# A change to a kernel

A Trainium2 kernel in raw Bass. Each change is traced through the code before it is run; then its result is given, and at the end why.

## The inputs

From the reference program:

~~~python
D_MODEL = 1024
BATCH = 1
SEQ = 1024
DEPTH = 1
DEC_BATCH = 8
DEC_SEQ = 4
PAST_LEN = 8192
PAGE_SIZE = 128
D_RG = D_MODEL
RG_BLOCKS = 8
RG_BLOCK_W = D_RG // RG_BLOCKS
RG_C = 8.0
CONV_W = 4
D_SSD = D_MODEL
SSD_HEAD_DIM = 64
SSD_HEADS = D_SSD // SSD_HEAD_DIM
SSD_GROUPS = 2
SSD_STATE = 128
SSD_CHUNK = 128
D_SSD_CONV = D_SSD + 2 * SSD_GROUPS * SSD_STATE
D_XA = D_MODEL
MEM_HEADS = 4
MEM_HEAD_DIM = D_XA // MEM_HEADS
N_MEM = 256
D_MIX = D_RG + D_SSD + D_XA
IN_SIZES = (D_RG, D_RG, D_SSD_CONV, D_SSD, SSD_HEADS, D_XA, D_XA)
D_IN = sum(IN_SIZES)
DEEPNORM_ALPHA = (2 * DEPTH) ** 0.25
DEEPNORM_BETA = (8 * DEPTH) ** -0.25
LN_EPS = 1e-5
RMS_EPS = 1e-5
kernel_name = 'hymba_style_rglru_ssd_memxattn_step'
~~~

The reference program's inputs, by name, type and shape:

~~~text
x_prompt: float32 [1, 1024, 1024]
x_sample: float32 [8, 4, 1024]
mem_prompt: float32 [1, 256, 1024]
state_rg_conv: float32 [1, 8, 3, 1024]
state_rg_h: float32 [1, 8, 1024]
state_ssd_conv: float32 [1, 8, 3, 1536]
state_ssd_h: float32 [1, 8, 16, 64, 128]
cache_mem_k: float32 [1, 8, 256, 4, 256]
cache_mem_v: float32 [1, 8, 256, 4, 256]
w_in: float32 [1, 1024, 6672]
rg_conv_w: float32 [1, 4, 1024]
rg_conv_b: float32 [1, 1024]
w_rg_a: float32 [1, 8, 128, 128]
b_rg_a: float32 [1, 1024]
w_rg_i: float32 [1, 8, 128, 128]
b_rg_i: float32 [1, 1024]
rg_lambda: float32 [1, 1024]
ssd_conv_w: float32 [1, 4, 1536]
ssd_conv_b: float32 [1, 1536]
ssd_dt_bias: float32 [1, 16]
ssd_a_log: float32 [1, 16]
ssd_d: float32 [1, 16]
ssd_norm_g: float32 [1, 1024]
w_mem_k: float32 [1, 1024, 1024]
w_mem_v: float32 [1, 1024, 1024]
w_out: float32 [1, 3072, 1024]
ln_g: float32 [1, 1024]
ln_b: float32 [1, 1024]
~~~

## The kernel

This version passes the check below. Parts that the changes do not touch are left out, as marked.

~~~python
from contextlib import ExitStack
import concourse.bass as bass
from concourse import mybir
import numpy as np
F32 = mybir.dt.float32
F32R = mybir.dt.float32r
ALU = mybir.AluOpType
ACT = mybir.ActivationFunctionType
AX = mybir.AxisListType
P = 128
D = 1024
NT = D // P
SEQ, NB, DS = 1024, 8, 4
ST = NB * DS
T = SEQ + ST
# ... lines 16 to 21 left out
NG, HG, HD, NS = 2, 8, 64, 128
NH = NG * HG
Q = 128
NC = SEQ // Q
# ... lines 26 to 32 left out
STEPS = 2 * NC + NG
# ... lines 34 to 59 left out
IN_SHAPES = dict(
# ... lines 61 to 64 left out
    c_ident=(P, P), c_mask=(P, P), c_smask=(ST, ST), c_sel=(P, NH), c_keep=(NH, Q + ST), c_batch=(3 * ST, NB),
# ... lines 66 to 73 left out
        self.eng, self.sem, self.n = eng, sem, 0
# ... lines 75 to 83 left out
def hybrid_step(nc, A, O):
    with ExitStack() as top:
        def sem(name):
            return top.enter_context(nc.semaphore(name))
# ... lines 88 to 102 left out
        mix = sb(top, "mix", [P, NT, T])
# ... lines 104 to 110 left out
        bank = top.enter_context(nc.psum_tensor("bank", [P, 8, 512], F32))
        scratch = nc.dram_tensor("partial", [P, NT, T], F32, kind="Internal").ap()
        acum_rows = nc.dram_tensor("acum_rows", [2, NH, SEQ], F32, kind="Internal").ap()
        s_cp = sb(top, "s_cp", [P, NT, 2])
        z_0s = sb(top, "z_0s", [P, ST])
# ... lines 116 to 121 left out
        s_acs = sb(cg, "s_acs", [P, T], F32R)
# ... lines 123 to 126 left out
        s_bat = sb(cg, "s_bat", [3 * ST, NB])
        s_maskr = sb(cg, "s_maskr", [P, P], F32R)
        s_smaskr = sb(cg, "s_smaskr", [ST, ST], F32R)
# ... lines 130 to 150 left out
        with ExitStack() as c:
# ... lines 152 to 154 left out
            d_keep = sb(c, "d_keep", [NH, Q + ST])
# ... lines 156 to 161 left out
            d_c2 = sb(c, "d_c2", [ST, ST])
# ... lines 163 to 166 left out
        with ExitStack() as cs:
# ... lines 168 to 171 left out
            k_EA = sb(cs, "k_EA", [P, 2, 4, Q])
            k_sk = sb(cs, "k_sk", [P, 2, 4, Q])
            k_bt = sb(cs, "k_bt", [P, 2, Q])
            e_EA = sb(cs, "e_EA", [P, NG, 4, ST])
            e_bt = sb(cs, "e_bt", [ST, NG, NS])
            k_n = sb(cs, "k_n", [P, NG, 2, 4 * Q], F32R)
            bc = sb(cs, "bc", [P, 4, T])
            with ExitStack() as c:
                c_edge = sb(c, "c_edge", [P, XBC, 27])
                c_xpad = sb(c, "c_xpad", [P, PADW + 1])
                k_nr = sb(c, "k_nr", [P, NG, 2, 4 * Q])
            k_L = sb(cs, "k_L", [P, 2, HG, Q])
            k_xs = sb(cs, "k_xs", [P, 2, HG, HD])
            k_xd = sb(cs, "k_xd", [P, 2, HG, HD])
            e_bm = sb(cs, "e_bm", [3 * ST, 2, NS], F32R)
            e_y = sb(cs, "e_y", [P, 2, 4, DS])
        e_h = wraw[:, 0:2, :]
        e_xd = wraw[0:ST, 2, :].rearrange("p (g h d) -> p g h d", g=NG, h=HG)
        free = (U_Z + AHEAD) % SLOTS
        e_xd3 = whi[0:3 * ST, free, :].rearrange("p (g c) -> p g c", g=NG)
        e_bt3 = wlo[0:3 * ST, free, 0:NG * NS].rearrange("p (g n) -> p g n", g=NG)
        cg.close()
        with ExitStack() as cx:
# ... lines 195 to 208 left out
            with ExitStack() as c:
                a_pt = sb(c, "a_pt", [P, NT, Q])
                x_pad = sb(c, "x_pad", [P, NT * T - 4 * D - NT * Q])
                b_q = sb(c, "b_q", [P, NT, NB * (ST + DS)])
# ... lines 213 to 220 left out
                b_g = sb(c, "b_g", [P, NT, ST])
# ... lines 222 to 227 left out
        hi_done = sem("hi_done")
        lo_done = sem("lo_done")
        lo_dve = sem("lo_dve")
        proj_ready = sem("proj_ready")
        proj_evac = sem("proj_evac")
        gate_tanh = sem("gate_tanh")
        gate_used = sem("gate_used")
        gate_mixed = sem("gate_mixed")
        phase_done = sem("phase_done")
        act_step, dve_step = sem("act_step"), sem("dve_step")
        sp_dve, sp_act = sem("sp_dve"), sem("sp_act")
        ident_in, ident_r = sem("ident_in"), sem("ident_r")
        x_in = [sem(f"x_in{i}") for i in range(NT)]
        x_hi, x_lo = sem("x_hi"), sem("x_lo")
        stored = sem("stored")
        rpar_in, rpar_ready = sem("rpar_in"), sem("rpar_ready")
        rw_in = [sem("rw_in0"), sem("rw_in1")]
        rg_conv = sem("rg_conv")
        rg_gates, rg_tanh = sem("rg_gates"), sem("rg_tanh")
        rg_decay = sem("rg_decay")
        rg_s, rg_root = sem("rg_s"), sem("rg_root")
        mix_hi, mix_lo = sem("mix_hi"), sem("mix_lo")
        out_ready, out_added = sem("out_ready"), sem("out_added")
        part_in = [sem(f"part_in{i}") for i in range(PARTS)]
        part_out = [sem(f"part_out{i}") for i in range(PARTS)]
        res_in, y_out = [sem(f"res_in{i}") for i in range(len(LN_COLS))], sem("y_out")
        const_set, d_zero = sem("const_set"), sem("d_zero")
        dw_in, d_in = sem("dw_in"), sem("d_in")
        d_hi, d_lo = sem("d_hi"), sem("d_lo")
        d_acum_ready, d_last, d_exp = sem("d_acum_ready"), sem("d_last"), sem("d_exp")
        d_diag, d_bcast, d_free = sem("d_diag"), sem("d_bcast"), sem("d_free")
        d_rows, d_decay, d_turned = sem("d_rows"), sem("d_decay"), sem("d_turned")
# ... lines 260 to 266 stand in the diff
        d_low, rows_out, chunk_in, k_fill, k_rows = sem("d_low"), sem("rows_out"), sem("chunk_in"), sem("k_fill"), sem("k_rows")
        k_btc, k_skip, k_out = sem("k_btc"), sem("k_skip"), sem("k_out")
        e_yd, e_ya = sem("e_yd"), sem("e_ya")
        k_xt, k_m = sem("k_xt"), sem("k_m")
        k_yd, k_hd = sem("k_yd"), sem("k_hd")
        k_dec, k_hm = sem("k_dec"), sem("k_hm")
        e_hi, e_lo = sem("e_hi"), sem("e_lo")
        e_b, e_hm = sem("e_b"), sem("e_hm")
        e_st, e_hd = sem("e_st"), sem("e_hd")
        hs_in = [sem(f"hs_in{i}") for i in range(2)]
        hs_out = [sem(f"hs_out{i}") for i in range(2)]
        z_sqd, z_ssd, z_last, z_gated, z0_evac = sem("z_sqd"), sem("z_ssd"), sem("z_last"), sem("z_gated"), sem("z0_evac")
        z_sum, z_std, z_g = sem("z_sum"), sem("z_std"), sem("z_g")
        ln_in, ln_acc, ln_mean = sem("ln_in"), sem("ln_acc"), sem("ln_mean")
        ln_off, ln_sqd, ln_sq = sem("ln_off"), sem("ln_sqd"), sem("ln_sq")
        ln_var, ln_std, ln_norm, ln_y = sem("ln_var"), sem("ln_std"), sem("ln_norm"), sem("ln_y")
        m_in, m_hid, m_lod, kt_ready, kt_evac = sem("m_in"), sem("m_hid"), sem("m_lod"), sem("kt_ready"), sem("kt_evac")
        v_unit, v_evac = sem("v_unit"), sem("v_evac")
        a_s, a_m, a_e, a_n, a_t, a_te, a_o, a_od = (
            sem("scores_ready"), sem("max_ready"), sem("exp_ready"), sem("probs_ready"), sem("probs_turned"),
            sem("turned_evac"), sem("attn_ready"), sem("attn_evac"))
        b_in = [sem("b_in0"), sem("b_in1")]
        b_q_ready, b_used, b_m, b_e, b_n, b_t, b_te = (sem("b_q_ready"), sem("b_used"), sem("b_m"), sem("b_e"),
                                                       sem("b_n"), sem("b_t"), sem("b_te"))
        b_out, b_ot = sem("b_out"), sem("b_ot")
        def z_unit(k):
            return U_Z if k == 0 else U_Z + 3 * k - 2
        def memory_unit(i):
            return U_Z + 3 * (i // 2) + 2 + i % 2 if i < 2 * NT - 2 else U_OSSD - 2 * NT + i
        def unit_used(n):
            for first, s in ((U_ORG, 0), (U_OSSD, 1), (U_OXA, 2)):
                if first <= n < first + 8:
# ... lines 299 to 332 left out
        def ln_pieces(i):
            each = NT // LN_PIECES[i]
            return [(sum(LN_PIECES[:i]) + p, slice(each * p, each * p + each)) for p in range(LN_PIECES[i])]
        def pair(u):
            return slice(2 * (u % 2), 2 * (u % 2) + 2), 3 + u % 2, 7 if u % 2 else 2, u % 2
        def gate_bank(c, w):
            return w if c == 1 else 6 + w
        def third(n):
            ob, c = n // 3 % NT, n % 3
            return slice(CW * c, CW * c + CW), ob
        def conv_parts(k):
            return (slice(0, CV),) if k < XBC - 1 else (slice(0, 2 * CW), slice(2 * CW, CV))
        def step_decays(e):
            L = k_L[:, e % 2]
            return L if e >= 2 else L[0:ST].rearrange("p h i -> p (h i)")[:, 0:HG * ST].rearrange("p (h i) -> p h i", h=HG)
        def step_shape(e):
            return (ST, NC) if e < 2 else (Q, (e - 2) // 2)
        block = top.enter_context(nc.Block())
        @block.sync
        def _(sp):
# ... lines 353 to 359 left out
            sp.dma_start(mix[:, 0, :], A["xT"][:, 0, :]).then_inc(x_in[0], 16)
            load_units(1)
            for k in range(1, NT):
                sp.dma_start(mix[:, k, :], A["xT"][:, k, :]).then_inc(x_in[k], 16)
# ... lines 364 to 368 left out
            for dst, src in ((d_w[:], A["w_dt"].rearrange("p k h -> p (k h)")), (d_hp[:, 0:2], A["head_par"]),
                             (s_cp[:], A["chan_par"]), (s_bat[:], A["c_batch"]), (c_par[:], A["ssd_par"]),
# ... lines 371 to 388 left out
            for part in range(2):
                sp.dma_start(acum_rows[part], s_acs[32 * part:32 * part + NH, 0:SEQ].bitcast(F32)).then_inc(rows_out, 16)
# ... lines 391 to 393 left out
            for part in range(2):
                for a in range(2):
                    r = 64 + 2 * NC * part + NC * a
                    for g in range(NG):
                        rows = acum_rows[part, HG * g + a:HG * g + HG:2, :].rearrange("t (c i) -> c t i", i=Q)
                        sp.dma_start(k_nr[r:r + NC, g, a, :].rearrange("c (t i) -> c t i", i=Q),
# ... lines 400 to 418 left out
            sp.wait_ge(k_seg, STEPS)
# ... lines 420 to 453 left out
        def _(pool):
            def lo_units(a, b):
                for n in range(a, b):
                    if n in lo_by_dve:
                        continue
# ... lines 459 to 463 left out
            nc.gpsimd.memset(s_acs[:].bitcast(F32), 0.0).then_inc(const_set, 1)
# ... lines 465 to 468 left out
            gtt = nc.gpsimd.tensor_tensor
            def decayed_x(e):
                q, tt = step_shape(e)
                g = e % 2
                pool.wait_ge(k_xt, e + 1)
                if e >= 4:
                    pool.wait_ge(k_st, e - 3)
                gtt(k_xd[:, g] if e >= 2 else e_xd[:, g], k_xs[0:q, g],
                    s_tok[0:q, tt, 32 + HG * g:32 + HG * g + HG].unsqueeze(2).to_broadcast([q, HG, HD]),
                    ALU.mult).then_inc(k_dec, 1)
            def decay_state(h, col, g, done):
                hv = h.rearrange("p (h d) -> p h d", h=HG)
                gtt(hv, hv, s_dec[:, col, HG * g:HG * g + HG].unsqueeze(2).to_broadcast([P, HG, HD]),
                    ALU.mult).then_inc(done, 1)
            def decay_prompt_state(e):
                g = e % 2
                pool.wait_ge(k_y, e + 1)
                pool.wait_ge(*((k_hd, e - 3) if e >= 4 else (k_zero, 1)))
                decay_state(k_h[:, 512 * g:512 * g + 512], (e - 2) // 2, g, k_hm)
            def add_sample_y(e):
                b, g = (e - 2) // 2, e % 2
                pool.wait_ge(e_yd, e - 1)
                if b == 0:
                    pool.wait_ge(k_yd, g + 1)
                y = mix[:, 4 * g:4 * g + 4, SEQ + DS * b:SEQ + DS * (b + 1)]
                gtt(y, y, e_y[:, e % 2], ALU.add).then_inc(e_ya, 1)
            def add_skip(e):
                g, tt = e % 2, (e - 2) // 2
                pool.wait_ge(k_skip, e - 1)
                pool.wait_ge(k_yd, e + 1)
                gtt(mix[:, 4 * g:4 * g + 4, tt * P:tt * P + Q], k_EA[:, e % 2], k_sk[:, e % 2], ALU.add).then_inc(k_out, 1)
# ... lines 500 to 514 stand in the diff
                decayed_x(e)
                if e >= 2:
# ... lines 517 to 522 stand in the diff
            for k in range(NT):
                lo_units(U_Z + 3 * k + 1 if k else U_Z + AHEAD, U_Z + 3 * k + (2 if k else 4))
                if k % 4 and k < NT - 1:
                    pool.wait_ge(z_sqd, k + 1)
                    if k % 4 > 1:
                        pool.wait_ge(z_ssd, k - 1 - k // 4)
                    nc.gpsimd.tensor_tensor(z_ss[:, k // 4, :], z_ss[:, k // 4, :], z_sq[:], ALU.add).then_inc(z_ssd, 1)
                if k:
                    lo_units(U_Z + 3 * k + 2, U_Z + 3 * k + 4)
            lo_units(U_OSSD + 1, UNITS)
            for i, (c0, w) in enumerate(LN_COLS):
                for ob in range(1, NT - (i == LN_LAST)):
                    pool.wait_ge(out_added, 6 * NT + NT * i + ob + 1)
                    if ob > 1:
                        pool.wait_ge(ln_acc, (NT - 1) * i + ob - 1)
                    gtt(o_acc[:, i, 0:w], o_acc[:, i, 0:w] if ob > 1 else o_res[:, 0, c0:c0 + w], o_res[:, ob, c0:c0 + w],
                        ALU.add).then_inc(ln_acc, 1)
        @block.tensor
        def _(pe):
            mm = nc.tensor.matmul
            def split_product(out, lh, ll, rh, rl, first, last):
                mm(out, lh, rh, start=first, stop=False)
                mm(out, lh, rl, start=False, stop=False)
                return mm(out, ll, rh, start=False, stop=last)
            def project(j, wh, wl, m, bank_free, beside=lambda i: None):
                def product(c, k):
                    cols = slice(CW * c, CW * c + CW)
                    return split_product(bank[0:m, 3 * (j % 2) + c, 0:CW], wh[:, k * m:(k + 1) * m],
                                         wl[:, k * m:(k + 1) * m], xh[:, k, cols], xl[:, k, cols],
                                         k == 0, k == NT - 1)
                if j == J_RG:
                    thirds = [(bank[:, c, 0:CW], slice(CW * c, CW * c + CW)) for c in range(3)]
                    pe.wait_ge(hi_done, 1)
                    for k in range(NT):
                        w = slice(k * P, (k + 1) * P)
                        pe.wait_ge(x_hi, k + 1)
                        for out, cols in thirds:
                            mm(out, wh[:, w], xh[:, k, cols], start=k == 0, stop=False)
                        pe.wait_ge(x_lo, k + 1)
                        for out, cols in thirds:
                            mm(out, wh[:, w], xl[:, k, cols], start=False, stop=False)
                        if k == 0:
                            pe.wait_ge(*split_ready(0))
                        for out, cols in thirds:
                            last = mm(out, wl[:, w], xh[:, k, cols], start=False, stop=k == NT - 1)
# ... lines 568 to 592 left out
            def out_project(s, base, wide, first_free, after_step=lambda n: None):
                def product(ob, c, k):
                    cols, w, u = slice(CW * c, CW * c + CW), slice(k * P, (k + 1) * P), (base + ob) % SLOTS
# ... lines 596 to 621 left out
            def out_normalised(turn_samples):
                def product(i, ob, k):
                    n, (c0, w), wc = NT * i + ob, LN_COLS[i], slice(k * P, (k + 1) * P)
# ... lines 625 to 640 left out
                def sums(i):
                    w = LN_COLS[i][1]
                    pe.wait_ge(ln_acc, (NT - 1) * i + NT - 1)
                    mm(bank[:, 6, 0:w], ones[:], o_acc[:, i, 0:w], start=True, stop=True).then_inc(ln_mean, 1)
                def squares(i):
                    w = LN_COLS[i][1]
                    pe.wait_ge(ln_sq, i + 1)
                    mm(bank[:, 7, 0:w], ones[:], o_sq[:, 0, 0:w], start=True, stop=True).then_inc(ln_var, 1)
# ... lines 649 to 665 left out
                mm(bank[:, 6, 0:w], ones[:], o_acc[:, LN_LAST, 0:w], start=True, stop=False)
                pe.wait_ge(out_added, 6 * NT + NT * len(LN_COLS))
                mm(bank[:, 6, 0:w], ones[:], o_res[:, NT - 1, c0:c0 + w], start=False, stop=True).then_inc(ln_mean, 1)
                for n, obs in ln_pieces(LN_LAST):
                    pe.wait_ge(ln_sqd, n + 1)
                    for ob in range(obs.start, obs.stop):
                        last = mm(bank[:, 7, 0:w], ones[:], o_sq[:, ob, 0:w], start=ob == 0, stop=ob == NT - 1)
                last.then_inc(ln_var, 1)
            pe.wait_ge(const_set, 1)
            for i in range(WARM):
                mm(bank[:, 7, 0:P], ones[:], ones[:], start=True, stop=True)
            for i in range(NT):
# ... lines 678 to 689 left out
                for c in range(3):
                    cols = slice(K1 + c * (CV // 3), K1 + (c + 1) * (CV // 3))
                    for w in range(2):
# ... lines 693 to 696 left out
                        mm(bank[:, gate_bank(c, w), 0:CV // 3], r_w[:, i % 2, w * P:(w + 1) * P], r_u[:, cols],
# ... lines 698 to 701 left out
            for c in range(3):
                for k in range(NT):
                    for x in (xh, xl):
                        last = mm(bank[0:48, 3 * (J_DT % 2) + c, 0:CW], d_ws[:, k, :], x[:, k, CW * c:CW * c + CW],
# ... lines 706 to 708 left out
            def ssd_prelude(n):
                if n == D_BCAST:
                    pe.wait_ge(d_diag, 1)
                    mm(bank[:, 7, 0:16 * NH], d_ones, d_lw[:, 0:16 * NH],
# ... lines 713 to 722 left out
                pe.wait_ge(*((proj_evac, 3 * NT + c + 1) if ob else (gate_used, 3 * (NT - 1) + c + 1)))
            out_project(0, U_ORG, 2, after_recurrence, ssd_prelude)
            leave_phase(pe)
            project_all(J_XBC, U_XBC, XBC, proj_evac, 3 * (NT + 1), "O0", lambda b: bank_added(0, b))
            leave_phase(pe)
            def before_scan(e):
                q, tt = step_shape(e)
                g = e % 2
                tk = slice(tt * P, tt * P + q)
                mask = s_maskr if e >= 2 else s_smaskr
                if e == 0:
                    pe.wait_ge(proj_evac, 3 * (NT + 1 + XBC))
                    pe.wait_ge(c_out, XBC - 1)
                else:
                    pe.wait_ge(k_m, e)
                if e >= 3:
                    pe.wait_ge(k_btc, e - 2)
                if e == 1:
                    enter_after(pe, "C")
                if e == 2:
                    pe.wait_ge(k_rows, 1)
                b = (e - 2) // 2
                if e >= 2:
                    pe.wait_ge(hs_in[b % 2], 16 * (b // 2 + 1))
                for t in range(4):
                    nc.tensor.transpose(bank[0:q, 0, t * P:(t + 1) * P], mix[:, 4 * g + t, tk], ident[:])
                    if e >= 2:
                        mm(bank[:, 1, 2 * P + t * DS:2 * P + (t + 1) * DS],
                           e_h[:, b % 2, 512 * g + t * P:512 * g + (t + 1) * P],
                           bc[:, 2 + g, SEQ + DS * b:SEQ + DS * (b + 1)], start=True, stop=True)
                nc.tensor.transpose(bank[0:q, 1, 0:P], bc[:, g, tk], ident[:])
# ... lines 754 to 765 stand in the diff
                        continue
                    for h in range(hn):
                        mm(bank[0:q, 2 + b, h * q:(h + 1) * q], s_sel[:, h0 + h, 0:1].to_broadcast([P, q]),
                           s_acs[:, tk], start=(h == 0), stop=False, skip_group_check=True)
                    mm(o, s_acs[:, tk], s_nsel[:, h0:h0 + hn].unsqueeze(2).to_broadcast([P, hn, q]),
                       start=False, stop=False, skip_group_check=True)
                    last = mm(o, identr[0:q, 0:q], mask[0:q, 0:q].unsqueeze(1).to_broadcast([q, hn, q]),
                              start=False, stop=True, skip_group_check=True)
                last.then_inc(k_seg, 1)
                if e:
                    pe.wait_ge(k_ea, e)
                for t in range(4):
                    h = HG * g + 2 * t
                    last = mm(bank[:, 7, t * q:(t + 1) * q], s_sel[:, h:h + 2, :].rearrange("p a d -> p (a d)"),
                              s_acs[:, tk], start=True, stop=True)
                last.then_inc(k_bcast, 1)
                if e >= 2:
                    pe.wait_ge(e_b, e - 1)
                    if e >= 3:
                        pe.wait_ge(*((k_hd, e - 3) if e >= 4 else (e_hd, 1)))
                    mm(bank[:, 6, :], e_bm[:, e % 2, :], e_xd3[:, g, :], start=True, stop=True).then_inc(e_st, 1)
            def finish_step(e):
                q, tt = step_shape(e)
                g = e % 2
                if e:
                    pe.wait_ge(k_yd, e)
                else:
                    pe.wait_ge(z0_evac, 3)
                if e >= 2:
                    pe.wait_ge(*((k_hd, e - 3) if e >= 4 else (k_zero, 1)))
                    for t in range(4):
                        mm(bank[:, 4, t * Q:(t + 1) * Q], k_h[:, (4 * g + t) * P:(4 * g + t + 1) * P],
                           bc[:, 2 + g, tt * P:tt * P + Q], start=True, stop=True)
                pe.wait_ge(k_m, e + 1)
                decayed = step_decays(e)
                for h in range(HG):
                    r = HD * (h % 2)
                    last = mm(bank[r:r + HD, 5, (h // 2) * q:(h // 2 + 1) * q], k_xs[0:q, g, h, :],
# ... lines 804 to 806 left out
                if e >= 2:
                    pe.wait_ge(k_dec, e + 1)
                    pe.wait_ge(k_btc, e - 1)
                    pe.wait_ge(*((e_hd, e) if e < STEPS - 1 else (k_hd, e - 2)))
                    mm(bank[:, 6, :], k_bt[:, g, :], k_xd[:, g].rearrange("p h d -> p (h d)"),
# ... lines 812 to 814 left out
            for e in range(1, STEPS):
                before_scan(e)
                finish_step(e - 1)
            finish_step(STEPS - 1)
# ... lines 819 to 829 left out
            def memory_values(half, j, n):
                if j == 0:
                    pe.wait_ge(*((v_evac, 1) if half else (kt_evac, NT)))
                for mt in range(2):
                    for k in (2 * j, 2 * j + 1):
                        wc = slice((k % 2) * 512, (k % 2) * 512 + 512)
# ... lines 836 to 839 left out
            def square_sums(g, thirds=range(3)):
                pe.wait_ge(const_set, 1)
                pe.wait_ge(gate_used, 3 * NT + (12 if g == 0 else 21))
                for c in thirds:
                    pe.wait_ge(*((z_last, c + 1) if g else (z_ssd, 3)))
                    mm(bank[:, 3 * ((J_Z + 5 + 3 * g) % 2) + c, 0:CW], ones[:], z_ss[:, g, CW * c:CW * c + CW],
                       start=True, stop=True).then_inc(z_sum, 1)
            for k in range(1, NT):
                def bank_free(c):
                    if k == 1:
                        pe.wait_ge(*((k_xt, STEPS), (k_m, STEPS), (k_exp, STEPS))[c])
# ... lines 851 to 853 left out
                    if k == 2 and c == 0:
                        pe.wait_ge(k_yd, STEPS)
# ... lines 856 to 887 left out
            def attend(u):
# ... lines 889 to 892 left out
                for j in range(4):
                    i = 2 * heads.start + j
                    for m in range(2):
                        last = mm(bank[:, bk, j * P:(j + 1) * P], vm[:, m, i * P:(i + 1) * P],
                                  a_pt[:, 2 * (i // 2) + m, :], start=(m == 0), stop=(m == 1))
                last.then_inc(a_o, 1)
            def scores(u):
# ... lines 900 to 902 left out
                for j in range(2):
                    h = heads.start + j
                    for d in range(2):
                        last = mm(bank[:, bk, j * NM:(j + 1) * NM],
                                  mix[:, 2 * h + d, t * P:(t + 1) * P], kT[:, 2 * h + d, :], start=(d == 0), stop=(d == 1))
                last.then_inc(a_s, 1)
            def sample_scores(b, d):
# ... lines 910 to 912 left out
                for h in range(MH):
                    i = 2 * h + d
                    last = mm(bank[h * ST:(h + 1) * ST, 6, 0:NM], b_q[:, i, b * ST:(b + 1) * ST],
                              b_kv[:, b % 2, i * NM:(i + 1) * NM], start=(b == 0 and d == 0),
                              stop=(b == NB - 1 and d == 1), skip_group_check=True)
# ... lines 918 to 927 left out
            def sample_values(b):
                n = NB + b
                pe.wait_ge(b_in[n % 2], 16 * (n // 2 + 1))
                for m in range(2):
                    for h in range(MH):
                        last = mm(bank[h * ST:(h + 1) * ST, 6, 0:MD], b_q[:, m * MH + h, b * ST:(b + 1) * ST],
                                  b_kv[:, n % 2, m * D + h * MD:m * D + (h + 1) * MD], start=(b == 0 and m == 0),
                                  stop=(b == NB - 1 and m == 1), skip_group_check=True)
# ... lines 936 to 963 left out
        def _(act):
# ... lines 965 to 967 left out
            def hi_units(upto):
                for n in range(his[0], min(upto, UNITS)):
# ... lines 970 to 972 left out
                    fn(hi_of(n), wraw[:, n % RAW, :], ACT.Copy).then_inc(hi_done, 1)
                his[0] = max(his[0], min(upto, UNITS))
            def evac(j, c, dst):
                act.wait_ge(proj_ready, 3 * j + c + 1)
                fn(dst[:, CW * c:CW * c + CW], bank[:, 3 * (j % 2) + c, 0:CW], ACT.Copy).then_inc(proj_evac, 1)
            def evac_padded(j, c, dst):
                act.wait_ge(proj_ready, 3 * j + c + 1)
                src = bank[:, 3 * (j % 2) + c, 0:CW]
                if c < 2:
                    fn(dst[:, K1 + CW * c:K1 + CW * c + CW], src, ACT.Copy).then_inc(proj_evac, 1)
                else:
                    fn(dst[:, K1 + CW * c:K1 + SEQ], src[:, 0:LP], ACT.Copy)
                    fn(padded_samples(dst)[:, :, K1:], src[:, LP:CW].rearrange("p (b i) -> p b i", i=DS),
                       ACT.Copy).then_inc(proj_evac, 1)
            def gate_thirds(j, dst):
                for c in range(3):
                    act.wait_ge(proj_ready, 3 * j + c + 1)
                    fn(dst[:, CW * c:CW * c + CW], bank[:, 3 * (j % 2) + c, 0:CW], ACT.Tanh, scale=0.5).then_inc(gate_tanh, 1)
# ... lines 991 to 996 left out
            def mix_hi_part(s, k, cols=slice(0, T)):
                fn(o_mh[s][:, mix_tile(s, k), cols], mix[:, k, cols], ACT.Copy).then_inc(mix_hi, 1)
# ... lines 999 to 1020 left out
            for k in range(NT):
                act.wait_ge(x_in[k], 16)
                fn(xh[:, k, :], mix[:, k, :], ACT.Copy).then_inc(x_hi, 1)
# ... lines 1024 to 1026 left out
            for i in range(NT):
# ... lines 1028 to 1031 left out
                if i == 0:
# ... lines 1033 to 1036 left out
                    own.did(fn(d_ws[:, :, NH:2 * NH], dw, ACT.Copy, scale=0.0))
                    fn(d_ws[:, :, 0:NH], dw, ACT.Copy).then_inc(d_hi, 1)
                    act.wait_ge(ident_in, 16)
                    fn(identr[:], ident[:], ACT.Copy).then_inc(ident_r, 1)
# ... lines 1041 to 1048 left out
                for c in range(3):
                    cols = slice(K1 + c * (CV // 3), K1 + (c + 1) * (CV // 3))
                    for w, dst in ((0, r_th), (1, r_v)):
                        act.wait_ge(rg_gates, 6 * i + 2 * c + w + 1)
                        fn(dst[:, cols], bank[:, gate_bank(c, w), 0:CV // 3], ACT.Tanh, scale=0.5,
# ... lines 1054 to 1056 left out
                cols = slice(K1, K1 + CV)
                cp = r_der[:, 0, i:i + 1]
                own.did(fn(r_a[:, cols], r_th[:, cols], ACT.Exp, scale=cp, bias=cp))
                fn(r_t[:, cols], r_th[:, cols], ACT.Tanh, scale=cp, bias=cp).then_inc(rg_decay, 1)
# ... lines 1061 to 1064 left out
                fn(r_xpad[:, cols], r_t[:, cols], ACT.Sqrt, scale=-0.25).then_inc(rg_root, 1)
            act.wait_ge(dw_in, 96)
            act.wait_ge(const_set, 3)
            for c in range(3):
                act.wait_ge(proj_ready, 3 * J_DT + c + 1)
                fn(d_raw[0:NH, CW * c:CW * c + CW], bank[0:NH, 3 * (J_DT % 2) + c, 0:CW], ACT.Copy)
                fn(d_raw[32:48, CW * c:CW * c + CW], bank[32:48, 3 * (J_DT % 2) + c, 0:CW], ACT.Copy).then_inc(proj_evac, 1)
            end_phase(act, "R")
            def ssd_prelude(q):
                if q == -1:
                    act.wait_ge(d_zero, 1)
                    own.did(fn(d_ts[0:NH, :], d_raw[0:NH, :], ACT.Identity, bias=d_hp[:, 0:1]))
                    fn(d_lw[:], d_raw[32:48, :], ACT.Copy).then_inc(d_exp, 1)
                if q == 0:
                    act.wait_ge(d_in, 80)
                    own.did(fn(s_maskr[:], d_c1[:], ACT.Copy))
                    own.did(fn(s_smaskr[:], d_c2[:], ACT.Copy))
                    own.did(fn(s_sel[:], d_c3[:].unsqueeze(2).to_broadcast([P, NH, HD]), ACT.Copy))
                    own.did(fn(s_nsel[:], d_c3[:], ACT.Copy, scale=-1.0))
# ... lines 1084 to 1088 left out
                if q == 7:
                    act.wait_ge(d_acum_ready, NC + 1)
                    act.wait_ge(const_set, 3)
                    own.did(fn(s_acs[64:96, 0:SEQ].rearrange("p (c i) -> p c i", i=Q),
                               d_c4[64:96, :].unsqueeze(2).to_broadcast([32, NC, Q]), ACT.Copy))
                    fn(s_acs[0:NH, :], d_acum[:], ACT.Copy).then_inc(d_hi, 1)
# ... lines 1095 to 1107 left out
            for g in range(NG):
                for a in range(2):
                    last = fn(k_n[:, g, a, :].rearrange("p (t i) -> p t i", i=Q),
                              s_nsel[:, HG * g + a:HG * g + HG:2].bitcast(F32).unsqueeze(2).to_broadcast([P, 4, Q]), ACT.Copy)
            fn(k_nr[64:96].rearrange("p g a c -> p (g a c)"),
               s_nsel[64:96, 0:1].bitcast(F32).to_broadcast([32, 8 * NG * Q]), ACT.Copy).then_inc(k_fill, 1)
            for k in range(XBC):
                if k == 3:
                    act.wait_ge(chunk_in, 16 * 8)
                    fn(k_n[64:96], k_nr[64:96], ACT.Copy).then_inc(k_rows, 1)
                if k:
                    act.wait_ge(c_conv, k)
                for c in range(3):
                    evac_padded(J_XBC + k, c, c_xpad)
                hi_units(min(U_XBC + k + SLOTS + 1, U_Z + AHEAD))
                for i, cols in enumerate(conv_parts(k)):
                    act.wait_ge(c_conv, k + 1 + i)
                    if k and not i:
                        act.wait_ge(c_out, k)
                    cols = slice(K1 + cols.start, K1 + cols.stop)
                    fn(c_t[:, cols], c_y[:, k % 2, cols], ACT.Tanh).then_inc(c_tanh, 1)
            end_phase(act, "C")
            for e in range(STEPS):
                q, _ = step_shape(e)
                g = e % 2
                if e == 0:
                    act.wait_ge(stored, 48)
                if e == 1:
                    act.wait_ge(proj_ready, 3 * J_Z + 3)
                    for c in range(3):
                        src = bank[:, 3 * (J_Z % 2) + c, 0:CW]
                        if c == 2:
                            fn(z_0s[:], src[:, LP:CW], ACT.Copy)
# ... lines 1141 to 1152 stand in the diff
                    fn(k_bt[:, g, :], bank[:, 1, 0:P], ACT.Copy).then_inc(k_btc, 1)
                act.wait_ge(k_seg, e + 1)
                if e >= 2:
                    act.wait_ge(k_y, e - 1)
                    fn(k_L[:, e % 2].rearrange("p (a h) i -> p a (h i)", a=2), bank[:, 2:4, :], ACT.Exp).then_inc(k_exp, 1)
                else:
                    fn(step_decays(e), bank[0:ST, 2, 0:HG * ST].rearrange("p (h i) -> p h i", h=HG),
                       ACT.Exp).then_inc(k_exp, 1)
# ... lines 1161 to 1166 stand in the diff
                    fn(e_bt3[ST:2 * ST, e, :], e_bt[:, e, :], ACT.Copy)
                    act.wait_ge(k_dec, e + 1)
                    xd = e_xd[:, e].rearrange("p h d -> p (h d)")
                    fn(e_xd3[0:ST, e, :], xd, ACT.Copy)
                    fn(e_xd3[2 * ST:3 * ST, e, :], xd, ACT.Copy).then_inc(e_hi, 1)
            end_phase(act, "K")
            act.wait_ge(stored, 64)
            act.wait_ge(const_set, 2)
            def deviations(g, thirds=range(3)):
                for c in thirds:
                    act.wait_ge(z_sum, 3 * g + c + 1)
                    fn(z_ss[:, g, CW * c:CW * c + CW], bank[:, 3 * ((J_Z + 5 + 3 * g) % 2) + c, 0:CW], ACT.Sqrt,
                       scale=1.0 / (4 * P), bias=eps[:, 0:1]).then_inc(z_std, 1)
            def scaled_hi(k):
                act.wait_ge(z_g, k + 1)
                mix_hi_part(1, k)
            for k in range(NT):
                if k:
                    act.wait_ge(gate_mixed, NT + k)
                if k == 0:
                    act.wait_ge(m_in, 16)
                    for h in (0, 4):
                        fn(m_h[:, h:h + 4, :], m_raw[:, h:h + 4, :], ACT.Copy).then_inc(m_hid, 1)
                if k == 1:
                    act.wait_ge(m_lod, 2)
                if k == NT - 1:
                    act.wait_ge(z_ssd, 5)
                    for c in range(3):
                        cols = slice(CW * c, CW * c + CW)
                        act.wait_ge(proj_ready, 3 * (J_Z + k) + c + 1)
                        fn(z_t[:, cols], bank[:, 3 * ((J_Z + k) % 2) + c, 0:CW], ACT.Tanh, scale=0.5).then_inc(gate_tanh, 1)
                        act.wait_ge(*((z_gated, c + 1) if c < 2 else (gate_mixed, 2 * NT)))
                        fn(z_sq[:, cols], mix[:, k, cols], ACT.Square).then_inc(z_sqd, 1)
                    hi_units(U_Z + 3 * k + 2)
                else:
                    if k:
                        gate_thirds(J_Z + k, z_t)
                    else:
                        fn(z_t[:, 0:SEQ], z_0, ACT.Tanh, scale=0.5).then_inc(gate_tanh, 1)
                        fn(z_t[:, SEQ:T], z_0s[:], ACT.Tanh, scale=0.5).then_inc(gate_tanh, 2)
# ... lines 1207 to 1214 left out
                    fn(z_sq[:] if k % 4 else z_ss[:, k // 4, :], mix[:, k, :], ACT.Square).then_inc(z_sqd, 1)
                if k == 4:
                    deviations(0)
                for i in range(2 if k else 0):
                    if k <= 4:
                        act.wait_ge(kt_ready, 2 * k - 2 + i + 1)
                        fn(kT[:, 2 * k - 2 + i, :], bank[:, 6 + i, 0:NM], ACT.Copy).then_inc(kt_evac, 1)
# ... lines 1222 to 1229 left out
                if k in (6, 7):
# ... lines 1231 to 1234 left out
                    for mt in range(2):
                        last = fn(vm[:, mt, 512 * half:512 * half + 512], bank[:, 6 + mt, :], ACT.Copy)
# ... lines 1237 to 1243 left out
            for k in range(NT):
                for c in range(3):
                    evac(J_Q + k, c, mix[:, k, :])
                hi_units(min(U_Q + k + SLOTS + 1, U_XG + AHEAD))
            def exps(u):
# ... lines 1249 to 1252 left out
                for j in range(2):
                    h = heads.start + j
                    last = fn(a_p[:, h, :], bank[:, bk, j * NM:(j + 1) * NM], ACT.Exp, scale=MD ** -0.5,
# ... lines 1256 to 1259 left out
            def turned(u):
# ... lines 1261 to 1264 left out
                fn(a_pt[:, 2 * heads.start:2 * heads.stop, :].rearrange("p a i -> p (a i)"), bank[:, bk, :],
                   ACT.Copy).then_inc(a_te, 1)
# ... lines 1267 to 1272 left out
            fn(b_p[:], bank[:, 6, 0:NM], ACT.Exp, scale=MD ** -0.5, bias=b_mx[:, 0:1], accum_out=b_sm[:, 0:1]).then_inc(b_e, 1)
            for k in range(NT):
                if k:
                    act.wait_ge(gate_mixed, 2 * NT + k)
                    mix_hi_part(2, k - 1, slice(0, SEQ))
                gate_thirds(J_XG + k, a_row)
                if k == 0:
                    act.wait_ge(stored, 96)
                    act.wait_ge(b_t, 1)
                    fn(b_q[:].rearrange("p t (b j) -> p t b j", j=ST + DS)[:, :, :, 0:DS],
                       bank[:, 7, 0:NT * ST].rearrange("p (t b j) -> p t b j", b=NB, j=DS), ACT.Copy).then_inc(b_te, 1)
                hi_units(U_XG + k + SLOTS + 1)
            act.wait_ge(gate_mixed, 3 * NT)
            mix_hi_part(2, NT - 1, slice(0, SEQ))
            hi_units(U_OXA + SLOTS + 1)
            act.wait_ge(gate_mixed, 3 * NT + 1)
            fn(o_mh2[:, :, SEQ:T], mix[:, :, SEQ:T], ACT.Copy).then_inc(mix_hi, 1)
# ... lines 1290 to 1294 left out
            for i, (c0, w) in enumerate(LN_COLS):
# ... lines 1296 to 1301 left out
                fn(o_dev[:, 0:w], bank[:, 7, 0:w], ACT.Sqrt, scale=1.0 / D, bias=eps[:, 0:1]).then_inc(ln_std, 1)
                act.wait_ge(ln_in, 16)
                for n, obs in ln_pieces(i):
                    act.wait_ge(ln_norm, n + 1)
                    for ob in range(obs.start, obs.stop):
                        y = o_res[:, ob, c0:c0 + w]
                        last = fn(y, y, ACT.Identity, scale=o_ln[:, ob, 0:1], bias=o_ln[:, ob, 1:2])
                    last.then_inc(ln_y, 1)
        @block.vector
        def _(dve):
# ... lines 1312 to 1326 left out
            def convolve(src, dst, w, b, ready, part=slice(0, CV)):
# ... lines 1328 to 1340 left out
            def gate_thirds(j, n, buf, kept=None):
                for c in range(3):
                    dve.wait_ge(gate_tanh, 3 * n + c + 1)
                    cols = slice(CW * c, CW * c + CW)
                    if c == 2 and kept is not None:
                        own.did(stt(kept, buf[:, SEQ:T], 1.0, bank[:, 3 * (j % 2) + c, LP:CW], ALU.add, ALU.mult))
                        cols = slice(CW * c, SEQ)
# ... lines 1348 to 1354 left out
            def mix_lo_part(s, k, cols=slice(0, T)):
                dve.wait_ge(mix_hi, NT * s + k + 1)
                tt_(ml[:, k, cols], mix[:, k, cols], o_mh[s][:, mix_tile(s, k), cols].bitcast(F32),
# ... lines 1358 to 1368 left out
            for k in range(NT):
                dve.wait_ge(x_hi, k + 1)
                tt_(xl[:, k, :], mix[:, k, :], xh[:, k, :].bitcast(F32), ALU.subtract).then_inc(x_lo, 1)
# ... lines 1372 to 1381 left out
            for i in range(NT):
# ... lines 1383 to 1400 left out
                cols = slice(K1, K1 + CV)
# ... lines 1402 to 1409 left out
                own.did(copy(padded_samples(r_v)[:, :, K1 - 1:K1], r_h0[:, i, :].unsqueeze(2)))
# ... lines 1411 to 1414 left out
                copy(r_last[:, i, 1:9].unsqueeze(2), padded_samples(r_th)[:, :, K1 + DS - 1:K1 + DS])
                stt(mix[:, i, 0:SEQ], r_th[:, K1:K1 + SEQ], 0.5, r_g[:, 0:SEQ], ALU.mult, ALU.mult)
                stt(sample(mix[:, i, :]), padded_samples(r_th)[:, :, K1:], 0.5, sample(r_g), ALU.mult,
                    ALU.mult).then_inc(gate_mixed, 1)
            end_phase(dve, "R")
            def ssd_prelude(q):
# ... lines 1421 to 1434 left out
                elif q == 6:
                    dve.wait_ge(d_in, 80)
                    for k in range(NTT):
                        m = min(P, T - k * P)
                        keep = d_keep[:, 0:Q] if k < NC else d_keep[:, Q:Q + ST]
# ... lines 1440 to 1442 left out
                    own.did(copy(d_al[:, 0:NC], d_acum[:, 0:SEQ].rearrange(r, i=Q)[:, :, Q - 1]))
                    own.settle()
                    copy(d_al[:, NC:16], sample(d_acum)[:, :, DS - 1]).then_inc(d_last, 1)
                elif q == 7:
                    dve.wait_ge(d_last, 1)
                    for cols, al, i in ((slice(0, SEQ), d_al[:, 0:NC], Q), (slice(SEQ, T), d_al[:, NC:16], DS)):
                        last = tt_(d_da[:, cols].rearrange(r, i=i), al.unsqueeze(2).to_broadcast([NH, 8, i]),
                                   d_acum[:, cols].rearrange(r, i=i), ALU.subtract)
                        if i == Q:
# ... lines 1452 to 1455 left out
                    tt_(s_acs[32:48, :], d_acum[:], s_acs[0:NH, :].bitcast(F32), ALU.subtract).then_inc(d_low, 1)
                    dve.wait_ge(d_exp, 2)
                    dve.wait_ge(ident_in, 16)
                    tt_(d_dg, ident[0:NH, 0:NH].unsqueeze(1).to_broadcast([NH, 16, NH]),
                        d_el[:].unsqueeze(2).to_broadcast([NH, 16, NH]), ALU.mult).then_inc(d_diag, 1)
# ... lines 1461 to 1463 left out
                elif q == D_TURN + 1:
                    dve.wait_ge(d_turned, 1)
                    own.did(copy(s_tok[:, 0:NC, :].rearrange("p a b -> p (a b)"), bank[:, 7, 0:NC * 48]))
                    own.did(copy(s_tok[0:ST, NC, :], bank[0:ST, 7, NC * 48:NTT * 48]))
# ... lines 1468 to 1474 left out
            def finish_xbc(k, i=0):
                dve.wait_ge(c_tanh, k + 1 + i)
                dst = mix[:, k, :] if k < NT else bc[:, k - NT, :]
# ... lines 1478 to 1505 left out
            def decays(e):
# ... lines 1507 to 1514 left out
                tt_(k_xs[0:q, g], bank[0:q, 0, :].rearrange("p (h d) -> p h d", h=HG),
                    s_tok[0:q, tt, HG * g:HG * g + HG].unsqueeze(2).to_broadcast([q, HG, HD]), ALU.mult).then_inc(k_xt, 1)
                if e < 2:
                    own.did(copy(e_bt[:, g, :], bank[0:q, 1, 0:P]))
                if e >= 2:
                    b = (e - 2) // 2
                    mine = slice(b * DS, (b + 1) * DS)
# ... lines 1522 to 1526 left out
                if e >= 2:
                    dve.wait_ge(e_st, e - 1)
# ... lines 1529 to 1531 left out
                dve.wait_ge(k_exp, e + 1)
                L = step_decays(e)
                tt_(L, L, bank[0:q, 1, P:P + q].unsqueeze(1).to_broadcast([q, HG, q]), ALU.mult).then_inc(k_m, 1)
            def finish_step(e):
# ... lines 1536 to 1544 left out
                for t in range(4 if e < 2 else 0):
                    x = mix[:, 4 * g + t, tt * P:tt * P + q]
                    last = stt(x, x, s_cp[:, 4 * g + t, 0:1], within[:, t, :], ALU.mult, ALU.add)
# ... lines 1548 to 1556 left out
            def split_sample_step(e):
                dve.wait_ge(e_hi, e + 1)
                own.did(tt_(e_bt3[2 * ST:3 * ST, e, :], e_bt[:, e, :], e_bt3[0:ST, e, :].bitcast(F32), ALU.subtract))
                tt_(e_xd3[ST:2 * ST, e, :], e_xd[:, e].rearrange("p h d -> p (h d)"), e_xd3[0:ST, e, :].bitcast(F32),
                    ALU.subtract).then_inc(e_lo, 1)
            for e in range(STEPS):
# ... lines 1563 to 1567 left out
            finish_step(STEPS - 1)
            dve.wait_ge(k_out, 2 * NC)
            dve.wait_ge(e_ya, 2 * NC)
            end_phase(dve, "K")
            def inverse_rms(g):
                for c in range(3):
                    cols = slice(CW * c, CW * c + CW)
# ... lines 1575 to 1577 left out
            def add_last_squares(c):
                cols = slice(CW * c, CW * c + CW)
                dve.wait_ge(z_sqd, NT + c)
                tt_(z_ss[:, 1, cols], z_ss[:, 1, cols], z_sq[:, cols], ALU.add).then_inc(z_last, 1)
            def last_gate():
                k = NT - 1
                for c in range(3):
                    cols = slice(CW * c, CW * c + CW)
# ... lines 1586 to 1589 left out
                    stt(mix[:, k, cols], mix[:, k, cols], 0.5, z_t[:, cols], ALU.mult, ALU.mult).then_inc(*((z_gated, 1) if c < 2 else (gate_mixed, 1)))
# ... lines 1591 to 1597 left out
            def scaled(k):
                stt(mix[:, k, :], mix[:, k, :], s_cp[:, k, 1:2], z_ss[:, k // 4, :], ALU.mult, ALU.mult).then_inc(z_g, 1)
            for k in range(NT):
# ... lines 1601 to 1606 left out
                if k == NT - 1:
                    last_gate()
                    continue
# ... lines 1610 to 1617 left out
                stt(mix[:, k, :], mix[:, k, :], 0.5, z_t[:], ALU.mult, ALU.mult).then_inc(gate_mixed, 1)
# ... lines 1619 to 1636 left out
            copy(b_q[:].rearrange("p t (b j) -> p t b j", j=ST + DS)[:, :, :, 0:DS],
                 mix[:, :, SEQ:T].rearrange("p t (b i) -> p t b i", i=DS)).then_inc(b_q_ready, 1)
            def attn_out(u):
# ... lines 1640 to 1642 left out
                copy(mix[:, 2 * heads.start:2 * heads.stop, t * P:(t + 1) * P],
                     bank[:, bk, :].rearrange("p (b i) -> p b i", i=P)).then_inc(a_od, 1)
            for u in range(HALVES):
# ... lines 1646 to 1656 left out
                tt_(p, p, sm.unsqueeze(2).to_broadcast([P, 2, NM]), ALU.mult).then_inc(a_n, 1)
# ... lines 1658 to 1667 left out
            for k in range(NT):
# ... lines 1669 to 1672 left out
                stt(mix[:, k, 0:SEQ], mix[:, k, 0:SEQ], 0.5, a_row[:, 0:SEQ], ALU.mult, ALU.mult).then_inc(gate_mixed, 1)
                if k:
                    mix_lo_part(2, k - 1, slice(0, SEQ))
            mix_lo_part(2, NT - 1, slice(0, SEQ))
            dve.wait_ge(b_ot, 1)
            own.settle()
            for d in range(2):
                last = stt(mix[:, d::2, SEQ:T], bank[:, 7, d * P:(d + 1) * P].rearrange("p (h i) -> p h i", h=MH), 0.5,
# ... lines 1681 to 1686 left out
            tt_(ml[:, :, SEQ:T], mix[:, :, SEQ:T], o_mh2[:, :, SEQ:T].bitcast(F32), ALU.subtract).then_inc(mix_lo, 1)
            end_phase(dve, "X")
            def all_rows(a, rows):
                return a.unsqueeze(1).to_broadcast([P, rows.stop - rows.start, a.shape[1]])
# ... lines 1691 to 1740 left out
def lay_out(i):
# ... lines 1742 to 1760 left out
    x_tok = np.concatenate([i["x_prompt"][0], i["x_sample"].reshape(ST, D)])
    f = np.float32
    upper = np.arange(P)[None, :] >= np.arange(P)[:, None]
    same = np.arange(ST)[:, None] // DS == np.arange(ST)[None, :] // DS
    keep = np.ones((NH, Q + ST), f)
    keep[:, 0] = 0
    keep[:, Q::DS] = 0
# ... lines 1768 to 1770 left out
    return dict(
# ... lines 1772 to 1782 left out
        h0T=i["state_ssd_h"][0].reshape(NB, D, NS).transpose(0, 2, 1),
# ... lines 1784 to 1787 left out
        c_smask=np.where(upper[0:ST, 0:ST] & same, f(0), f(-1e30)), c_sel=sel, c_keep=keep,
        c_chunk=np.concatenate([np.zeros((64, NC), f), np.tile(np.eye(NC, dtype=f), (4, 1)), np.zeros((32, NC), f)]),
        c_batch=np.tile(np.arange(ST)[:, None] // DS == np.arange(NB)[None, :], (3, 1)).astype(f),
    )
def kernel(**inputs):
# ... lines 1793 to 1805 left out
    return (
        y[0:SEQ].reshape(1, SEQ, D), y[SEQ:T].reshape(NB, DS, D),
        rg_edge[0:K1].reshape(1, 1, K1, D), rg_last[0:1].reshape(1, 1, D), ssd_edge[0:K1].reshape(1, 1, K1, XBC * P),
        np.ascontiguousarray(r["h_prompt"].T).reshape(1, 1, NH, HD, NS),
        tokens(r["mem_kT"]).reshape(1, 1, NM, MH, MD), r["mem_v"].transpose(1, 0, 2).reshape(1, 1, NM, MH, MD),
        rg_edge[K1:].reshape(1, NB, K1, D), rg_last[1:].reshape(1, NB, D), ssd_edge[K1:].reshape(1, NB, K1, XBC * P),
        np.ascontiguousarray(r["h_sample"].transpose(0, 2, 1)).reshape(1, NB, NH, HD, NS),
    )
~~~

## The check

Each version is built for the chip and then run in the instruction-level simulator with its race detector on. The run must end, and the outputs must be finite and agree with the reference within bounds. A version can fail by a data race, a semaphore race, a deadlock, NaN or inf, wrong values, a read of memory that it has not written, or a refusal by the build. The simulator fills memory that was never written with NaN and refuses most reads of bytes that still belong to an earlier tile. The race detector takes semaphore waits and drains, with what follows from them, as order. Queue order serves between TensorE's matmuls and transposes, except in the row-tile case below; on another engine it does not order a compute instruction's write after an earlier compute instruction's read, whatever the distance. It also counts as data races, when nothing orders them, two engines on one PSUM bank and 32-partition quadrant, reads included; two matmuls from different row tiles of one tiling mode into one bank and quadrant; and two Pool instructions in which different Q7 cores both read or both write the same 16 partitions, the cores being counted from each operand's start partition. A wait on an engine's compute instruction covers its earlier compute instructions. Most reads of SBUF or PSUM bytes last written under another tensor's name are refused, padding included.

## Change 1, to the kernel above

~~~diff
--- before.py
+++ after.py
@@ -260,7 +260,7 @@
         c_conv, c_tanh, c_out = sem("c_conv"), sem("c_tanh"), sem("c_out")
         c_edges = sem("c_edges")
         k_turned = sem("k_turned")
-        k_seg, k_bcast = sem("k_seg"), sem("k_bcast")
+        k_seg, k_bcast, k_fut = sem("k_seg"), sem("k_bcast"), sem("k_fut")
         k_y, k_st = sem("k_y"), sem("k_st")
         k_exp, k_ea = sem("k_exp"), sem("k_ea")
         k_zero = sem("k_zero")
@@ -500,15 +500,19 @@
             enter_after(pool, "C")
             nc.gpsimd.memset(k_h[:], 0.0).then_inc(k_zero, 1)
             pool.wait_ge(*split_ready(U_Z + AHEAD - 1))
+            def batch_b(e):
+                b, g = (e - 2) // 2, e % 2
+                if e >= 4:
+                    pool.wait_ge(e_st, e - 3)
+                if b == 0:
+                    pool.wait_ge(e_lo, e - 1)
+                gtt(e_bm[:, e % 2, :], e_bt3[:, g, :].bitcast(F32), s_bat[:, b:b + 1].to_broadcast([3 * ST, NS]),
+                    ALU.mult).then_inc(e_b, 1)
             for e in range(STEPS):
                 if e >= 2:
                     b, g = (e - 2) // 2, e % 2
-                    if e >= 4:
-                        pool.wait_ge(e_st, e - 3)
-                    if b == 0:
-                        pool.wait_ge(e_lo, e - 1)
-                    gtt(e_bm[:, e % 2, :], e_bt3[:, g, :].bitcast(F32), s_bat[:, b:b + 1].to_broadcast([3 * ST, NS]),
-                        ALU.mult).then_inc(e_b, 1)
+                    if e <= 3:
+                        batch_b(e)
                     pool.wait_ge(k_turned, e + 1)
                     pool.wait_ge(hs_in[b % 2], 16 * (b // 2 + 1))
                     decay_state(e_h[:, b % 2, 512 * g:512 * g + 512], NC + b, g, e_hm)
@@ -517,6 +521,8 @@
                     add_sample_y(e)
                 if e > 2:
                     decay_prompt_state(e - 1)
+                    if e < STEPS - 1:
+                        batch_b(e + 1)
                     add_skip(e - 1)
             decay_prompt_state(STEPS - 1)
             add_skip(STEPS - 1)
@@ -754,12 +760,17 @@
                 mm(bank[0:q, 1, P:P + q], bc[:, g, tk], bc[:, 2 + g, tk], start=True, stop=True).then_inc(k_turned, 1)
                 if e:
                     pe.wait_ge(k_exp, e)
+                if e > 2:
+                    pe.wait_ge(k_fut, e - 2)
                 banks = 1 if q < Q else 2
                 hn = HG // banks
                 for b in range(banks):
                     h0 = HG * g + hn * b
                     o = bank[0:q, 2 + b, 0:hn * q]
-                    if e >= 2:
+                    if e > 2:
+                        last = mm(o, s_acs[:, tk], k_n[:, g, b, :], start=False, stop=True, skip_group_check=True)
+                        continue
+                    if e == 2:
                         mm(o, s_acs[:, tk], k_n[:, g, b, :], start=True, stop=False, skip_group_check=True)
                         last = mm(o, identr[:], mask[:].unsqueeze(1).to_broadcast([q, hn, q]),
                                   start=False, stop=True, skip_group_check=True)
@@ -1141,12 +1152,6 @@
                             src = src[:, 0:LP]
                         fn(z_0[:, CW * c:min(CW * c + CW, SEQ)], src, ACT.Copy).then_inc(z0_evac, 1)
                 if e >= 2:
-                    if e >= 4:
-                        act.wait_ge(k_out, e - 3)
-                    for t in range(4):
-                        tk = slice(P * ((e - 2) // 2), P * ((e - 2) // 2) + P)
-                        last = fn(k_sk[:, g, t, :], mix[:, 4 * g + t, tk], ACT.Copy, scale=s_cp[:, 4 * g + t, 0:1])
-                    last.then_inc(k_skip, 1)
                     act.wait_ge(k_turned, e + 1)
                     if e >= 4:
                         act.wait_ge(k_st, e - 3)
@@ -1161,6 +1166,17 @@
                 act.wait_ge(k_bcast, e + 1)
                 fn(k_EA[:, g] if e >= 2 else e_EA[:, e], bank[:, 7, 0:4 * q].rearrange("p (t i) -> p t i", t=4),
                    ACT.Exp).then_inc(k_ea, 1)
+                if 2 <= e < STEPS - 1:
+                    act.wait_ge(k_exp, e + 1)
+                    fn(bank[:, 2:4, :].rearrange("p a (h i) -> p (a h) i", i=Q),
+                       s_maskr[:].bitcast(F32).unsqueeze(1).to_broadcast([P, HG, Q]), ACT.Copy).then_inc(k_fut, 1)
+                if e >= 2:
+                    if e >= 4:
+                        act.wait_ge(k_out, e - 3)
+                    for t in range(4):
+                        tk = slice(P * ((e - 2) // 2), P * ((e - 2) // 2) + P)
+                        last = fn(k_sk[:, g, t, :], mix[:, 4 * g + t, tk], ACT.Copy, scale=s_cp[:, 4 * g + t, 0:1])
+                    last.then_inc(k_skip, 1)
                 if e < 2:
                     act.wait_ge(k_m, e + 1)
                     fn(e_bt3[0:ST, e, :], e_bt[:, e, :], ACT.Copy)
~~~

### Trace

1. The diff, in order.
 - Semaphore `k_fut` is added.
 - Pool: the `e_bm` product becomes `batch_b(e)`. It is called in iteration e for e = 2, 3, and one step ahead as `batch_b(e + 1)` after `decay_prompt_state(e - 1)`. It touches `e_bm`, `e_b`, `e_st`, `e_lo`.
 - PE: for e > 2 the banks 2 and 3 product uses `start=False`, drops the mask matmul and waits on `k_fut`.
 - ACT: the `k_sk` block with its wait `act.wait_ge(k_out, e - 3)` leaves the head of the step.
 - ACT: after the `k_EA` exponential, a Copy of `s_maskr` into banks 2 and 3 increments `k_fut`. The `k_sk` block, with its wait, stands after that.

2. Counts of `k_fut`. STEPS = 2*8 + 2 = 18. ACT increments for 2 <= e < 17, so e = 2..16, 15 times. PE waits `k_fut >= e - 2` for e = 3..17, values 1..15. At e = 3 it needs 1, from ACT step 2. At e = 10 it needs 8, from ACT step 9. At e = 17 it needs 15, from ACT step 16. Each fill needs `k_bcast >= e + 1`, given in `before_scan(e)`, which PE issues before `before_scan(e + 1)`. No cycle arises.

3. Does accumulation onto ACT-written data hold? At e = 2 the first matmul has `start=True` over all 512 columns and 128 partitions of bank 2, and again of bank 3, so every written bit ends set. The Trainium skill's PSUM page states that ScalarE writes neither set nor clear the bits, and a matmul without `first_mm` adds where the bit is set. From e = 3 to 17 the scan puts no `start=True` in these banks on the printed lines: step matmuls go to 0, 1, 4, 5, 6, 7. The sum is mask + product: 0 + x = x, and -1e30 + x stays hugely negative, so Exp gives 0. Row p of the fill is `s_maskr[p, :]` for all eight heads, the same as identity-transposed times mask. The values agree.

4. Is the fill legal and ordered? The output view is [128, 8, 128] fp32, 1024 words over two banks; heads merge because 4*128 = 512. The dtype is 4 bytes, as a ScalarE PSUM write requires. `act.wait_ge(k_exp, e + 1)` makes the Exp's read of the banks complete before the overwrite, and also covers ACT's own earlier write of `s_maskr`. PE writes those banks next only after `k_fut`. Later users wait `(k_exp, STEPS)`, and step 17 has no fill. The fill closes.

5. Pool's `batch_b`. The order is `batch_b(2)` in iteration 2, `batch_b(3)` and `batch_b(4)` in iteration 3, `batch_b(5)` in iteration 4, up to `batch_b(17)` in iteration 16, giving 16 increments in step order. For `batch_b(4)` the wait is `e_st >= 1`, the step 2 read of slot 0; for `batch_b(17)` it is `e_st >= 14`, the step 15 read of slot 1. Each slot is free in time. Could it deadlock? `decay_prompt_state(e - 1)` waits `k_y >= e`, from PE `finish_step(e - 1)`, which follows `before_scan(e)`. That waits `e_b >= e - 1`, given by `batch_b(e)` in iteration e - 1, or in iteration 3 itself before the wait when e = 3. It closes.

6. The moved `k_sk` block. `k_sk[:, g]` is double-buffered. Its new place still waits `k_out >= e - 3`, that is `add_skip(e - 2)`, before overwriting. `add_skip(e - 1)` waits `k_skip >= e - 2`, given at ACT step e - 1. The block's own buffer is safe, and the waits form no loop: ACT step e needs `add_skip(e - 2)`, which needs ACT step e - 2 and `k_yd >= e - 1`.

7. What else did the old position of `k_out >= e - 3` cover? `add_skip(e)` is `gtt(mix[...], k_EA[:, e % 2], k_sk[:, e % 2], ALU.add)`, so Pool reads `k_EA` as well. ACT step e writes `fn(k_EA[:, g] ...)` into the slot that `add_skip(e - 2)` reads. Formerly the wait stood ahead of that write in the same step; now it stands behind. At e = 4: ACT overwrites `k_EA[:, 0]`, while `add_skip(2)` reads `k_EA[:, 0]` at the end of Pool iteration 3.

8. Does another wait order the two? ACT step 4's waits before the write are `k_turned >= 5`, `k_st >= 1`, `k_seg >= 5`, `k_y >= 3` and `k_bcast >= 5`.
 - `k_st >= 1` and `k_y >= 3` come from PE `finish_step(2)`, whose Pool dependence is `k_dec >= 3`, the `decayed_x(2)` of Pool iteration 2.
 - `k_turned`, `k_seg` and `k_bcast` come from `before_scan(4)`. Its waits up to the broadcast are `k_m >= 4`, `k_btc >= 2`, `hs_in`, `k_exp >= 4`, `k_fut >= 2` and `k_ea >= 4`. The `e_b >= 3` wait comes after the broadcast; moreover `batch_b(4)` precedes `add_skip(2)` in iteration 3.
 - `k_m >= 4` is DVE `decays(3)`, some of whose lines are left out. A natural Pool dependence there, on `e_hm` or `k_dec`, reaches the start of iteration 3 at most, before `add_skip(2)`.
 - ACT's own earlier steps wait, at step 3, on no `k_out`, since that wait begins at e = 4.
 No printed chain reaches `add_skip(2)`, nor `k_yd >= 3` on which it waits.

9. Middle and last trips. At e = 10 the write to slot 0 lacks `k_out >= 7`; the previous ACT step's late wait gives only `k_out >= 6`, which is `add_skip(7)`, slot 1. At e = 17 the write to slot 1 lacks `k_out >= 14`; step 16 gives 13. So the order lags one step throughout, and the write has no wait covering the read of its own slot.

10. Weighing. The mask preload, its written bits, the counts and `batch_b` hold. The relocation takes the only printed guard of `k_EA` away from its write: ACT's write and Pool's read of the same SBUF bytes have nothing between them, from e = 4 on. The detector works on order, so this is expected to be reported as a data race irrespective of timing. Wrong sums in `mix` could follow from it, but the race is met first. The only uncertainty is a hidden DVE wait on `k_out`.

Verdict before the run: it fails with a data race (chance of passing: 7 in 100).

### Result

The version failed with a data race.

~~~text
RaceCondition: Single-core race (core 0)
WRITE(k_EA) without proper synchronization with prior op READ(k_EA) which is Pool instruction #59, but this WRITE is only synchronized with Pool instructions through #54.
Prior Instruction I-495 :  PL TensorTensor wait:S[k_yd]>=3 out=[dt.float32@mix_set:[[8448, 128], [1056, 4], [1, 128]]] in=[dt.float32@k_EA_set:[[1024, 128], [1, 512]], dt.float32@k_sk_set:[[1024, 128], [1, 512]]] op=AluOpType.add  update:S[k_out]++1
Current Instruction I-9277 : ACT Activation wait:S[k_bcast]>=5 out=[dt.float32@k_EA_set:[[1024, 128], [1, 512]]] in=[dt.float32@bank_set+3584:[[4096, 128], [1, 512]], 0, 1, 0] func=ActivationFunctionType.Exp  update:S[k_ea]++1
~~~

## Trying a fix

Step 7 found it. The prior op, Pool #59 with `k_yd` >= 3, is `add_skip(2)`; the current write, with `k_bcast` >= 5, is ACT's `k_EA` exponential at e = 4, ordered only through Pool #54. The `k_out` wait must stand before that write.

~~~diff
--- before.py
+++ after.py
@@ -1164,4 +1164,6 @@
                     fn(step_decays(e), bank[0:ST, 2, 0:HG * ST].rearrange("p (h i) -> p h i", h=HG),
                        ACT.Exp).then_inc(k_exp, 1)
+                if e >= 4:
+                    act.wait_ge(k_out, e - 3)
                 act.wait_ge(k_bcast, e + 1)
                 fn(k_EA[:, g] if e >= 2 else e_EA[:, e], bank[:, 7, 0:4 * q].rearrange("p (t i) -> p t i", t=4),
@@ -1172,6 +1174,4 @@
                        s_maskr[:].bitcast(F32).unsqueeze(1).to_broadcast([P, HG, Q]), ACT.Copy).then_inc(k_fut, 1)
                 if e >= 2:
-                    if e >= 4:
-                        act.wait_ge(k_out, e - 3)
                     for t in range(4):
                         tk = slice(P * ((e - 2) // 2), P * ((e - 2) // 2) + P)
~~~

At e = 4 the write now waits for `k_out` >= 1, which is `add_skip(2)`; at e = 17 it waits for 14, `add_skip(15)`. The later `k_sk` writes stay covered by the same wait. No cycle shows: `add_skip(e - 2)` needs `k_skip` from ACT step e - 2 and `k_yd` >= e - 1, and the kernel before the change waited even earlier. The remaining risk is a second fault in the bank preload or in a left-out line. Chance of passing: 90 in 100.

The patched version passed the check.

The pass confirms that `act.wait_ge(k_out, e - 3)` ahead of the `k_EA` exponential cures the race, and that the later `k_sk` writes need no second wait; the patched version was not run on a chip. The slot needs the order before this exponential; because ACT issues in order, the mask fill behind it, which does not touch `k_EA`, now also comes after `add_skip(e - 2)`. The mask fill, `batch_b` and the later `k_sk` block stay.

## Why change 1 failed

The deciding rule, in the check and the message, is that only waits and drains, with what follows from them, order a write after another engine's read. Before the change the `k_out` wait at the head of the ACT step, written for `k_sk`, protected the later `k_EA` write too. The Trainium skill's architecture page calls unsynchronised concurrent access a real hazard, so a chip could mix a later step's decays into `mix`; not run.

The trace in hindsight. The forecast was right. Step 7 decided it, by asking what else the moved wait covered; step 9's counts recount correctly (7 needed and 6 given at e = 10; 14 and 13 at e = 17). Step 4 says "Later users wait `(k_exp, STEPS)`"; the printed lines give that only to c = 2 at k = 1, while k = 2, c = 0 waits `(k_yd, STEPS)`, behind the first wait in PE's order, so its conclusion holds. Step 8's "natural Pool dependence" was a guess about left-out lines of `decays`; "through #54" agrees with its bound, before `add_skip(2)`. Step 8's first bullet is incomplete: PE's `finish_step(2)` follows `before_scan(3)`, whose `e_b >= 2` is `batch_b(3)` of iteration 3, though that too precedes `add_skip(2)`. The message settles step 10's doubt about a hidden wait on `k_out`. The patched version keeps the mask fill and `batch_b`, so the closings of steps 2 to 5 stand under the check.

To carry over. When a block is moved later together with its wait, list every buffer that is read or written by the signalling instruction, by the earlier ones on its engine and by those whose signals they waited for. Then check each compute access that the wait used to precede and that conflicts with earlier compute, not only those inside the moved block: each needs this wait, another chain of waits or, against its own engine's earlier compute, an explicit drain (between TensorE's matmuls and transposes queue order serves, except in the row-tile case).
